# A change to a kernel

A Trainium2 kernel in Tile. Each change is traced through the code before it is run; then its result is given, and at the end why.

## The inputs

From the reference program:

~~~python
D_MODEL = 1024
BATCH = 1
SEQ = 1024
DEPTH = 2
CHUNK = 64
Q_BLOCK = 128
ROPE_THETA = 500000.0
NORM_EPS = 1e-6
N_MIXERS = 2
DA_HEADS = 8
DA_HEAD_DIM = D_MODEL // (2 * DA_HEADS)
DA_ROT = DA_HEAD_DIM // 4
MLA_HEADS = 16
MLA_Q_RANK = 384
MLA_KV_RANK = 256
MLA_NOPE = 64
MLA_ROPE = 32
MLA_V = 64
FFN_HIDDEN = 2816
CONV_WIDTH = 3
N_DA_LAYERS = (DEPTH + N_MIXERS - 1) // N_MIXERS
N_MLA_LAYERS = DEPTH // N_MIXERS
kernel_name = "hybrid_diffattn_mla_convffn"
_drawn_inputs = setup_inputs
def setup_inputs(seed: int = 0) -> dict:
    key = jax.random.key(seed)
    ks = jax.random.split(key, 24)
    f32 = jnp.float32
    def nrm(k, shape, scale):
        return jax.random.normal(k, shape, f32) * scale
    def gain(k, shape):
        return 1.0 + 0.01 * jax.random.normal(k, shape, f32)
    mla_in = MLA_Q_RANK + MLA_KV_RANK + MLA_ROPE
    return {
        "x": jax.random.normal(ks[0], (BATCH, SEQ, D_MODEL), f32),
        "attn_norm_g": gain(ks[1], (DEPTH, D_MODEL)),
        "ffn_norm_g": gain(ks[2], (DEPTH, D_MODEL)),
        "da_w_qkv": nrm(ks[3], (N_DA_LAYERS, D_MODEL, 3 * D_MODEL), D_MODEL ** -0.5),
        "da_lam_q1": nrm(ks[4], (N_DA_LAYERS, DA_HEAD_DIM), 0.1),
        "da_lam_k1": nrm(ks[5], (N_DA_LAYERS, DA_HEAD_DIM), 0.1),
        "da_lam_q2": nrm(ks[6], (N_DA_LAYERS, DA_HEAD_DIM), 0.1),
        "da_lam_k2": nrm(ks[7], (N_DA_LAYERS, DA_HEAD_DIM), 0.1),
        "da_subln_g": gain(ks[8], (N_DA_LAYERS, 2 * DA_HEAD_DIM)),
        "da_w_o": nrm(ks[9], (N_DA_LAYERS, D_MODEL, D_MODEL), D_MODEL ** -0.5),
        "mla_w_in": nrm(ks[10], (N_MLA_LAYERS, D_MODEL, mla_in), D_MODEL ** -0.5),
        "mla_q_norm_g": gain(ks[11], (N_MLA_LAYERS, MLA_Q_RANK)),
        "mla_kv_norm_g": gain(ks[12], (N_MLA_LAYERS, MLA_KV_RANK)),
        "mla_w_uq": nrm(ks[13], (N_MLA_LAYERS, MLA_Q_RANK, MLA_HEADS * (MLA_NOPE + MLA_ROPE)), MLA_Q_RANK ** -0.5),
        "mla_w_ukv": nrm(ks[14], (N_MLA_LAYERS, MLA_KV_RANK, MLA_HEADS * (MLA_NOPE + MLA_V)), MLA_KV_RANK ** -0.5),
        "mla_w_o": nrm(ks[15], (N_MLA_LAYERS, MLA_HEADS * MLA_V, D_MODEL), (MLA_HEADS * MLA_V) ** -0.5),
        "ffn_w_up": nrm(ks[16], (DEPTH, D_MODEL, 2 * FFN_HIDDEN), D_MODEL ** -0.5),
        "ffn_conv_w": nrm(ks[17], (DEPTH, CONV_WIDTH, 2 * FFN_HIDDEN), CONV_WIDTH ** -0.5),
        "ffn_conv_b": nrm(ks[18], (DEPTH, 2 * FFN_HIDDEN), 0.01),
        "ffn_w_down": nrm(ks[19], (DEPTH, FFN_HIDDEN, D_MODEL), FFN_HIDDEN ** -0.5),
        "final_norm_g": gain(ks[20], (D_MODEL,)),
    }
def setup_inputs(seed=0):
    import zlib
    import numpy as np
    out = dict(_drawn_inputs(seed))
    spreads = {}
    factors = {'attn_norm_g': 3.952,
     'ffn_norm_g': 6.366,
     'da_subln_g': 7.177,
     'mla_q_norm_g': 8.0,
     'mla_kv_norm_g': 21.677,
     'ffn_conv_b': 6.612,
     'final_norm_g': 34.883}
    for name, (base, spread) in spreads.items():
        noise = np.random.default_rng([zlib.crc32(name.encode()), seed]).standard_normal(out[name].shape)
        drawn = base * np.exp(spread * noise) if base else spread * noise
        out[name] = __import__('jax').numpy.asarray(drawn.astype(out[name].dtype))
    for name, factor in factors.items():
        out[name] = (out[name] * factor).astype(out[name].dtype)
    return out
~~~

## The kernel

This version passes the check below. Parts that the changes do not touch are left out, as marked.

~~~python
from contextlib import ExitStack
from types import SimpleNamespace
import numpy as np
import concourse.bass as bass
import concourse.tile as tile
from concourse import mybir
from concourse.masks import make_identity
F32 = mybir.dt.float32
F32R = mybir.dt.float32r
AF = mybir.ActivationFunctionType
ALU = mybir.AluOpType
AX = mybir.AxisListType
PSUM = bass.MemoryType.PSUM
DRAM = bass.MemoryType.DRAM
P = 128
S = 1024
D = 1024
NT = S // P
KD = D // P
EPS = 1e-6
NEG = -3.0e38
DA_HEADS = 8
DA_ROT = 16
LAMBDA_INIT = 0.8 - 0.6 * float(np.exp(-0.3 * 0))
MLA_HEADS = 16
Q_RANK = 384
KV_RANK = 256
MLA_ROPE = 32
MLA_SCALE = (64 + 32) ** -0.5
FFN = 2816
NF = FFN // P
def blocks(n, step=512):
    return [(a, min(step, n - a)) for a in range(0, n, step)]
class Ring:
    def __init__(self, k, *places):
        self.k, self.places, self.n = k, places, 0
    def __call__(self, shape, dt=F32):
        place = self.places[self.n % len(self.places)]
        self.n += 1
        return self.k.at(place, shape, dt)
class Trunk:
    def __init__(self, tc, ctx, a):
        self.tc, self.nc, self.ctx, self.a = tc, tc.nc, ctx, a
        pool = lambda name, **kw: ctx.enter_context(tc.tile_pool(name=name, bufs=1, **kw))
        self.const = pool("const")
        self.sm = pool("sm")
        self.mem = pool("mem")
        self.ps = pool("ps", space=PSUM)
        self.dr = pool("dr", space=DRAM)
        self.n = 0
        for kind, count, size in (("s", 14, 2048), ("u", 16, 1024), ("h", 12, 512)):
            for i in range(count):
                self.at(f"{kind}{i}", [P, size])
    def name(self, s):
        self.n += 1
        return f"{s}_{self.n}"
    def t(self, pool, tag, shape, bufs, dt=F32):
        return pool.tile(shape, dt, tag=tag, bufs=bufs, name=self.name(tag))
    def at(self, place, shape, dt=F32):
        if isinstance(place, str):
            return self.t(self.mem, place, shape, 1, dt)
        size = int(np.prod(shape[1:]))
        piece = place[: shape[0], :size]
        if dt != F32:
            piece = piece.bitcast(dt)
        if len(shape) == 3:
            piece = piece.rearrange("p (a b) -> p a b", b=shape[2])
        return piece
    def ring(self, *places):
        return Ring(self, *places)
    def cut(self, place, size=1024):
        tile = self.at(place, [P, 2048])
        return [tile[:, i : i + size] for i in range(0, 2048, size)]
    def stat(self, w=1):
        return self.t(self.sm, f"st{w}", [P, w], 16)
    def big(self):
        return self.t(self.ps, "S", [P, 1024], 2)
    def bank(self, tag="b"):
        return self.t(self.ps, tag, [P, 512], 1 if tag == "u" else 3)
    def mm3(self, out, lh, ll, rh, rl, first, last):
        mm = self.nc.tensor.matmul
        mm(out, lh, rl, start=first, stop=False)
        mm(out, lh, rh, start=False, stop=False)
        mm(out, ll, rh, start=False, stop=last)
    def hi(self, out, src, eng=None):
        if eng is self.nc.vector:
            eng.tensor_copy(out, src)
        else:
            self.nc.scalar.copy(out, src)
    def lo(self, out, src, hi, eng=None):
        (eng or self.nc.vector).tensor_sub(out, src, hi.bitcast(F32))
    def fetch(self, src, w):
        raw = self.raw([P, w])
        self.nc.sync.dma_start(raw, src)
        return raw
    def split(self, place, raw, eng=None):
        w = self.at(place, [P, 2, raw.shape[-1]], F32R)
        self.hi(w[:, 0, :], raw)
        self.lo(w[:, 1, :], raw, w[:, 0, :], eng or self.nc.gpsimd)
        return w[:, 0, :], w[:, 1, :]
    def scale(self, x, s, eng):
        if eng == "A":
            self.nc.scalar.mul(x, x, s)
        else:
            self.nc.gpsimd.tensor_mul(x, x, s.to_broadcast(list(x.shape)))
    def rstd(self, x, junk, n):
        nc = self.nc
        s, r = self.stat(), self.stat()
        nc.scalar.activation(junk, x, AF.Square, accum_out=s)
        nc.vector.tensor_scalar(s, s, 1.0 / n, EPS, ALU.mult, ALU.add)
        nc.gpsimd.tensor_tensor(r, s, self.mhalf, ALU.pow)
        return r
    def rsqrt(self, ring, r, x, scale):
        nc = self.nc
        v, t = ring([P, 512]), ring([P, 512])
        nc.scalar.activation(v, x, AF.Identity, bias=self.eps, scale=scale)
        nc.scalar.activation(t, v, AF.Ln)
        nc.scalar.activation(r, t, AF.Exp, scale=-0.5)
        nc.gpsimd.tensor_mul(t, r, r)
        nc.vector.scalar_tensor_tensor(t, t, -0.5, v, ALU.mult, ALU.mult)
        nc.vector.scalar_tensor_tensor(r, t, 1.5, r, ALU.add, ALU.mult)
    def turn_blocks(self, src, dst):
        n = src.shape[-1] // P
        ps = self.bank()
        for k in range(n):
            self.nc.tensor.transpose(ps[:, k * P : (k + 1) * P], src[:, k * P : (k + 1) * P], self.ident)
        v = ps[:, : n * P].rearrange("p (k s) -> p k s", s=P)
        self.hi(dst(0), v)
        self.lo(dst(1), v, dst(0))
    def gain(self, place, src):
        g = self.at(place, [P, src.shape[-1]])
        self.nc.sync.dma_start(g, src.partition_broadcast(P))
        return g
    def constants(self):
        nc, a = self.nc, self.a
        c = lambda name, shape, dt=F32: self.const.tile(shape, dt, name=name, tag=name)
# ... lines 137 to 164 left out
    def rope(self, ring, acc, cos, sin, half_rot, rows=P):
        nc = self.nc
        r, sw = ring([P, 512]), ring([P, 512])
        swap = [i + half_rot if i < half_rot else i - half_rot if i < 2 * half_rot else i for i in range(32)]
        nc.scalar.copy(r[:rows], acc[:rows])
        nc.vector.stream_shuffle(sw[:rows], acc[:rows], swap)
        nc.gpsimd.tensor_mul(r[:rows], r[:rows], cos[:rows])
        nc.gpsimd.tensor_mul(sw[:rows], sw[:rows], sin[:rows])
        nc.gpsimd.tensor_add(r[:rows], r[:rows], sw[:rows])
        return r
    def turn(self, ring, p, probs):
        out = []
        for g in range(p + 1):
            ps = self.bank()
            which = [(0, 0), (0, 1), (1, 0), (1, 1)] if g < p else [(0, 0), (0, 1), (1, 1)]
            for j, (kb, t) in enumerate(which):
                k = (2 * g + kb) * P
                self.nc.tensor.transpose(ps[:, j * P : (j + 1) * P], probs[t][:, k : k + P], self.ident)
            m = len(which) * P
            x = ring([P, 2, 512], F32R)
            h, l = x[:, 0, :], x[:, 1, :]
            self.hi(h[:, :m], ps[:, :m])
            self.lo(l[:, :m], ps[:, :m], h[:, :m])
            out.append((h, l))
        return out
    @staticmethod
    def key_blocks(p, pt):
        for kb in range(2 * p + 2):
            last = kb == 2 * p + 1
            w = P if last else 2 * P
            yield kb, [x[:, (kb % 2) * 256 : (kb % 2) * 256 + w] for x in pt[kb // 2]], 2 * P - w
    @staticmethod
    def run(gen, n=None):
        while gen and (n is None or n > 0):
            try:
                next(gen[0])
            except StopIteration:
                gen.pop(0)
                continue
            if n is not None:
                n -= 1
    def steps(self, attend, units, prepare, n):
        steps = []
        for t in range(n + 2):
# ... lines 209 to 229 left out
    def diff_attention(self, o_d, prefetch):
        nc, a = self.nc, self.a
        H = [[[self.at(f"s{4 * half + 2 * part + g}", [P, 4, 512], F32R) for g in range(2)] for half in range(2)] for part in range(2)]
        tab = self.at("s12", [P, 2, S])
        self.raw = self.ring(*self.cut("s13"))
        self.w = self.ring("s8", "s9", "s10", "s11")
        R = SimpleNamespace(
            k=self.ring("u0", "u1", "u2"), qh=self.ring("u3", "u4"), v=self.ring("u5", "u6", "u7"),
            P=self.ring("u8", "u9", "u10", "u11", "u12"), pT=self.ring("u13", "u14", "u15"),
# ... lines 239 to 242 left out
        raws = {}
        def fetch_w(h, which):
            if h < DA_HEADS:
                raws[h, which] = self.fetch(a["da_wqkv"][h, which], D)
        def split_w(h, which):
            if h < DA_HEADS:
                raw = raws.pop((h, which))
                w = self.w([P, 2, D], F32R)
                self.hi(w[:, 0, :], raw)
                self.lo(w[:, 1, :], raw, w[:, 0, :], nc.gpsimd)
                heads[h]["w", which] = w[:, 0, :], w[:, 1, :]
        def fetch_x(i):
            x = R.P([P, D])
            nc.sync.dma_start(x, a["x"][i * P : (i + 1) * P, :])
            return x
        def token_tile(i, x):
            r = self.rstd(x, self.big(), D)
            nc.vector.scalar_tensor_tensor(x, x, r, g, ALU.mult, ALU.mult)
            s = slice((i % 4) * P, (i % 4 + 1) * P)
            for kg in range(2):
                self.turn_blocks(x[:, kg * 512 : (kg + 1) * 512], lambda part: H[part][i // 4][kg][:, :, s])
        def unit(h, which, half):
            hd = heads[h]
            return self.da_unit(R, H, hd["w", which], which, half, hd, tab)
        xs = [fetch_x(0)]
        g = self.gain("s11", a["attn_norm_g"][0])
        xs += [fetch_x(1), fetch_x(2)]
        fetch_w(0, 1)
# ... lines 271 to 284 left out
        self.run([unit(0, 0, 0)])
        for i in range(4, NT):
            if i + 3 < NT:
                xs += [fetch_x(i + 3)]
            token_tile(i, xs[i])
        self.run([unit(0, 2, 0)])
        def prepare(t):
            h, p = divmod(t, 4)
            if p == 0:
                split_w(h + 1, 1)
                fetch_w(h + 1, 0)
            if p == 1:
                split_w(h + 1, 0)
                fetch_w(h + 1, 2)
            if p == 2:
                split_w(h + 1, 2)
            if p == 3:
                fetch_w(h + 2, 1)
            if h + 1 == DA_HEADS:
                prefetch()
        def units(t):
            h, p = divmod(t, 4)
            todo = [[(h, 1, 1), (h, 2, 1)], [(h, 0, 1), (h + 1, 1, 0)], [(h + 1, 0, 0)], [(h + 1, 2, 0)]][p]
            return [unit(*u) for u in todo if u[0] < DA_HEADS]
        self.steps(lambda t: DaStep(self, R, *divmod(t, 4), heads, o_d), units, prepare, 4 * DA_HEADS)
    def da_unit(self, R, H, W, which, half, hd, tab):
        nc = self.nc
        acc = self.bank("u")
        for k in range(KD):
# ... lines 314 to 316 left out
            if k == 3:
                yield
        if which == 2:
            v = R.rope([P, 512])
            nc.scalar.copy(v, acc)
            yield
            hd["v"][half] = x = R.v([P, 2, 512], F32R)
            self.turn_blocks(v, lambda part: x[:, part, :].rearrange("p (k s) -> p k s", s=P))
            return
        s = slice(half * 512, (half + 1) * 512)
        r = self.rope(R.rope, acc, tab[:, 0, s], tab[:, 1, s], DA_ROT // 2)
        lo, up = slice(0, 64), slice(64, 128)
        if which == 1:
            hd["k"][half] = k = R.k([P, 2, 512], F32R)
            scale = 64 ** -0.5
            for c, own, other in ((0, lo, up), (1, up, lo)):
                nc.scalar.mul(k[own, c, :], r[own], scale)
                nc.vector.scalar_tensor_tensor(k[other, c, :], r[own], scale, k[own, c, :].bitcast(F32), ALU.mult, ALU.subtract)
        else:
            qh, ql = hd["q"][half] = R.qh([P, 2, 512], F32R), R.ql([P, 512], F32R)
            for c, own, other in ((0, lo, up), (1, up, lo)):
                self.hi(qh[own, c], r[own])
                self.hi(qh[other, c], r[own], nc.vector)
                self.lo(ql[own], r[own], qh[own, c], nc.gpsimd)
    PAIRS = [(q, q + 4) for q in range(4)]
    def project(self, i, ks, W, o_d, os, raw):
        nc = self.nc
        s = slice(i * P, (i + 1) * P)
        o = raw([P, 4, P])
        nc.sync.dma_start(o, o_d[ks[0] : ks[0] + 4, :, s].rearrange("k p s -> p k s"))
        oh, ol = (os([P, 4, P], F32R) for _ in range(2))
        self.hi(oh, o)
        self.lo(ol, o, oh, nc.gpsimd)
        def into(y, b):
            for j, k in enumerate(ks):
                self.mm3(y, oh[:, j, :], ol[:, j, :], W[k][0][:, b : b + 512], W[k][1][:, b : b + 512], j == 0, j == 3)
        return into
    def project_first(self, W, o_d, os, x_src, at, early):
        nc = self.nc
        X = [None] * NT
        for q, pair in enumerate(self.PAIRS):
            for i in pair:
                X[i] = at(q, i)
                nc.sync.dma_start(X[i], x_src[i * P : (i + 1) * P, :])
                into = self.project(i, range(0, 4), W, o_d, os, self.raw)
                if q < early:
                    for b in (0, 512):
                        y = self.bank("u")
                        into(y, b)
                        nc.vector.tensor_add(X[i][:, b : b + 512], X[i][:, b : b + 512], y)
                else:
                    y = self.big()
                    for b in (0, 512):
                        into(y[:, b : b + 512], b)
                    nc.vector.tensor_add(X[i], X[i], y)
        return X
    def project_rest(self, W, o_d, os, X, at, x_d, g, junk, places, nat, more):
        nc = self.nc
        T = {}
        sums = {}
        def operand(name, q):
            if name not in T:
                T[name] = [self.at(place, [P, 4, 512], F32R) for place in places[name]]
            a, b = (X[i] for i in self.PAIRS[q])
            first, rest = slice(0, 512), slice(512, 1024)
            if name in ("B11", "B21", "B22"):
                src = {"B11": a[:, first], "B21": a[:, rest], "B22": b[:, rest]}[name]
            elif name == "T1":
                src = sums[q] = nat([P, 512])
                nc.gpsimd.tensor_sub(src, b[:, first], a[:, first])
            elif name == "T2":
                src = sums[q]
                nc.vector.tensor_sub(src, b[:, rest], src)
            elif name == "T4":
                src = sums[q]
                nc.vector.tensor_sub(src, a[:, rest], src)
            else:
                src = more([P, 512])
                nc.gpsimd.tensor_sub(src, b[:, rest], b[:, first])
            s = slice(q * P, (q + 1) * P)
            self.turn_blocks(src, lambda part: T[name][part][:, :, s])
        def add(i):
            into = self.project(i, range(4, 8), W, o_d, os, self.raw)
            y = self.big()
            for b in (0, 512):
                into(y[:, b : b + 512], b)
            x, X[i] = X[i], at(i, X[i])
            nc.vector.tensor_add(X[i], x, y)
            nc.sync.dma_start(x_d[i * P : (i + 1) * P, :], X[i])
            return self.rstd(X[i], junk, D)
        def norm(i, r):
            nc.vector.scalar_tensor_tensor(X[i], X[i], r, g, ALU.mult, ALU.mult)
        def second(q, r):
            norm(q + 4, r)
            operand("B22", q)
            operand("T1", q)
            if q < 3:
                operand("T3", q)
        r = [None] * 4
        for q in range(4):
            r0 = add(q)
            if 0 < q < 3:
                second(q - 1, r[q - 1])
            r[q] = add(q + 4)
            norm(q, r0)
            operand("B11", q)
            operand("B21", q)
        def more_of(*which):
            return lambda: [operand(*x) for x in which]
        return T, [
            lambda: [second(q, r[q]) for q in (2, 3)], more_of(("T2", 0), ("T2", 1), ("T2", 2)), more_of(("T2", 3), ("T3", 3), ("T4", 0)),
            more_of(("T4", 1), ("T4", 2)), more_of(("T4", 3)),
        ]
    ORDER = [("A11", "B11"), ("S2", "T2"), ("S1", "T1"), ("S3", "T3"), ("A12", "B21"), ("A22", "T4"), ("S4", "B22")]
    ORDER0 = [("A11", "B11"), ("A12", "B21"), ("S1", "T1"), ("S4", "B22"), ("S2", "T2"), ("S3", "T3"), ("A22", "T4")]
    def up(self, layer, T, pl, g_d, late):
        nc, a = self.nc, self.a
        ring, sums = self.ring(*pl.w), self.ring(*pl.sums)
        order = lambda n: (self.ORDER if n >= 7 else self.ORDER0)[n % 7]
        W, raws, made = {}, {}, {}
        made_ready = []
        def prepare(n):
            f = n // 7
            made_ready.append(n)
            if f >= NF:
                return
            if n % 7 == 0:
                raws[f] = [self.fetch(a["ffn_up"][layer, half * NF + f], D) for half in range(2)]
            (gate, val), first, rest = raws[f], slice(0, 512), slice(512, 1024)
            def sum_of(name):
                if (f, name) not in made:
                    x, y, op = {
                        "S1": lambda: (val[:, first], val[:, rest], ALU.add),
                        "S2": lambda: (sum_of("S1"), gate[:, first], ALU.subtract),
                        "S3": lambda: (gate[:, first], val[:, first], ALU.subtract),
                        "S4": lambda: (gate[:, rest], sum_of("S2"), ALU.subtract),
                    }[name]()
                    made[f, name] = sums([P, 512])
                    nc.vector.tensor_tensor(made[f, name], x, y, op)
                return made[f, name]
            name = order(n)[0]
            src = {"A11": gate[:, first], "A12": gate[:, rest], "A22": val[:, rest]}.get(name)
            if src is None:
                src = sum_of(name)
            W[n] = w = ring([P, 2, 512], F32R)
            self.hi(w[:, 0, :], src)
            self.lo(w[:, 1, :], src, w[:, 0, :], nc.gpsimd)
        AHEAD = len(pl.w) - 1
        for n in range(2):
            prepare(n)
        first, rest = slice(0, 512), slice(512, 1024)
        for f in range(NF):
            one, two = self.big(), self.big()
            bank = dict(S1=one[:, first], S3=one[:, rest], A22=two[:, first], S4=two[:, rest])
            u = [self.at(place, [P, S]) for place in pl.u]
            gate, val = u
            add = nc.vector.tensor_add
            for j in range(7):
                n = 7 * f + j
                name, t = order(n)
                w = W.pop(n)
                out = bank.get(name)
                if out is None:
                    out = self.bank()
                for k in range(4):
                    wh, wl = (w[:, part, k * P : (k + 1) * P] for part in range(2))
                    rh, rl = (T[t][part][:, k, :] for part in range(2))
                    self.mm3(out, wh, wl, rh, rl, k == 0, k == 3)
                if name == "A11":
                    nc.scalar.copy(val[:, first], out)
                elif name == "S2":
                    add(gate[:, rest], out, val[:, first])
                elif name == "S3":
                    add(val[:, rest], out, gate[:, rest])
                    add(gate[:, rest], bank["S1"], gate[:, rest])
                elif name == "A12":
                    add(gate[:, first], out, val[:, first])
                elif name == "A22":
                    add(val[:, first], out, val[:, rest])
                    add(val[:, rest], bank["S1"], val[:, rest])
                if j == 6:
                    add(gate[:, rest], bank["S4"], gate[:, rest])
                if late:
                    late.pop(0)()
                upto = n + AHEAD if not late else n + 3
                while len(made_ready) <= upto:
                    prepare(len(made_ready))
            t = [self.at(place, [P, S]) for place in pl.t]
            for half in (1, 0):
                cv = self.conv[layer][:, half * NF + f, :]
                nc.scalar.activation(t[half], u[half], AF.Identity, bias=cv[:, 3:4], scale=cv[:, 2:3])
                nc.vector.scalar_tensor_tensor(t[half][:, 1:], u[half][:, : S - 1], cv[:, 1:2], t[half][:, 1:], ALU.mult, ALU.add)
                nc.vector.scalar_tensor_tensor(t[half][:, 2:], u[half][:, : S - 2], cv[:, 0:1], t[half][:, 2:], ALU.mult, ALU.add)
            nc.scalar.activation(t[0], t[0], AF.Silu)
            nc.vector.tensor_mul(t[0], t[0], t[1])
            nc.scalar.dma_start(g_d[f], t[0])
    def down(self, layer, pl, g_d, x_d, done, ahead):
        nc, a = self.nc, self.a
        ring = self.ring(*pl.down)
        self.raw = self.ring(*pl.first_raw)
        X = []
        bounds = np.cumsum([0] + pl.groups)
        ops = {}
        def load(n):
            ops[n] = []
            for f in range(bounds[n], bounds[n + 1]):
                pair = []
                for src in (g_d[f], a["ffn_down"][layer, f * P : (f + 1) * P, :]):
                    raw = self.fetch(src, D)
                    w = ring([P, 2, D], F32R)
                    self.hi(w[:, 0, :], raw)
                    self.lo(w[:, 1, :], raw, w[:, 0, :], nc.gpsimd)
                    pair.append(w)
                ops[n].append(pair)
        load(0)
        for i in range(NT):
            X.append(self.at(pl.X[i], [P, D]))
            nc.sync.dma_start(X[i], x_d[i * P : (i + 1) * P, :])
        late = []
        for n, size in enumerate(pl.groups):
            if n == 1:
                self.raw = self.ring(*pl.down_raw)
            if n + 1 < len(pl.groups):
                load(n + 1)
            for i in range(NT):
                s = slice(i * P, (i + 1) * P)
                y = self.big()
                for j, (g, w) in enumerate(ops[n]):
                    for b in (slice(0, 512), slice(512, 1024)):
                        self.mm3(y[:, b], g[:, 0, s], g[:, 1, s], w[:, 0, b], w[:, 1, b], j == 0, j == size - 1)
                nc.vector.tensor_add(X[i], X[i], y)
                if n + 1 == len(pl.groups):
                    late.append(done(i, X[i]))
                    if i >= 2:
                        late.pop(0)()
            ahead(n)
        for d in late:
            d()
    PACKS = [[("q", j), ("kv", 2 * j), ("kv", 2 * j + 1)] for j in range(4)] + [[("q", 4), ("q", 5)], [("q", 6)], [("q", 7)]]
    def mla_input(self, W, hts, v_d):
        nc, a = self.nc, self.a
        where = {}
        for (wh, wl), blocks_of in zip(W, self.PACKS):
            off = 0
            for kind, k in blocks_of:
                m = 384 if kind == "q" else 288
                where[kind, k] = wh[:, off : off + m], wl[:, off : off + m]
                off += m
        g = self.gain("u7", a["mla_g"])
        places = iter(["u0", "u1", "u2", "u3", "u12", "u13", "u8", "u9"])
        cq, cq2, ckv = [[], []], [[], []], [[], []]
        for half in range(2):
            for part in range(2):
                cq[part].append(self.at(next(places), [P, 2, 512], F32R))
                ckv[part].append(self.at(next(places), [P, 2, 512], F32R))
                cq2[part].append(self.at(f"h{2 * half + part}", [P, 512], F32R))
        cT = SimpleNamespace(q=lambda part, half, k: cq2[part][half] if k == 2 else cq[part][half][:, k, :],
                             kv=lambda part, half, k: ckv[part][half][:, k, :])
        kp = [self.at(f"h{4 + half}", [MLA_ROPE, 512]) for half in range(2)]
        rope, nats = self.ring("h6", "h7"), self.ring("u10", "u11")
        late = SimpleNamespace()
        def latents(i):
            acc = self.big()
            for k in range(KD):
                for b, m, kind in ((0, 384, "q"), (512, 288, "kv")):
                    wh, wl = where[kind, k]
                    self.mm3(acc[:, b : b + m], hts[i][:, 0, k, :], hts[i][:, 1, k, :], wh, wl, k == 0, k == KD - 1)
            nat = nats([P, 672])
            for b, m, off in ((0, 384, 0), (512, 256, 384)):
                d = nat[:, off : off + m]
                r = self.rstd(acc[:, b : b + m], d, m)
                nc.vector.scalar_tensor_tensor(d, acc[:, b : b + m], r, g[:, off : off + m], ALU.mult, ALU.mult)
            nc.scalar.copy(nat[:, 640:672], acc[:, 768:800])
            return nat
        def turn(i, nat):
            half = i // 4
            s = slice((i % 4) * P, (i % 4 + 1) * P)
            ps = self.bank()
            for j in range(3):
                nc.tensor.transpose(ps[:, j * P : (j + 1) * P], nat[:, j * P : (j + 1) * P], self.ident)
            v = ps.rearrange("p (k s) -> p k s", s=P)
            for dst, src in ((cq, v[:, 0:2]), (cq2, v[:, 2])):
                h, l = (x[half][:, s] if dst is cq2 else x[half][:, :, s] for x in dst)
                self.hi(h, src)
                self.lo(l, src, h)
            ps = self.bank()
            for j in range(2):
                nc.tensor.transpose(ps[:, j * P : (j + 1) * P], nat[:, (3 + j) * P : (4 + j) * P], self.ident)
            nc.tensor.transpose(ps[:MLA_ROPE, 256:384], nat[:, 640:672], self.ident)
            v = ps[:, :256].rearrange("p (k s) -> p k s", s=P)
            self.hi(ckv[0][half][:, :, s], v)
            self.lo(ckv[1][half][:, :, s], v, ckv[0][half][:, :, s])
            nc.scalar.copy(kp[half][:, s], ps[:MLA_ROPE, 256:384])
        def values(i):
            half = i // 4
            s = slice((i % 4) * P, (i % 4 + 1) * P)
            y = self.big()
            for b in (0, 512):
                for k in range(2):
                    ch, cl = (cT.kv(part, half, k)[:, s] for part in range(2))
                    self.mm3(y[:, b : b + 512], ch, cl, late.wv[k][0][:, b : b + 512], late.wv[k][1][:, b : b + 512], k == 0, k == 1)
            vs = self.raw([P, D])
            nc.scalar.copy(vs, y)
            nc.sync.dma_start(v_d[:, :, i].rearrange("h p e -> p h e"), vs.rearrange("p (h e) -> p h e", e=P))
        def rotary(half):
            s = slice(half * 512, (half + 1) * 512)
            r = self.rope(rope, kp[half], late.tab[:, 0, s], late.tab[:, 1, s], MLA_ROPE // 2, MLA_ROPE)
            t = nats([MLA_ROPE, 2, 512], F32R)
            self.hi(t[:, 0, :], r[:MLA_ROPE])
            self.lo(t[:, 1, :], r[:MLA_ROPE], t[:, 0, :], nc.gpsimd)
            for j, k in enumerate(late.kT):
                for r0 in (64, 96):
                    self.hi(k[r0 : r0 + 32, :, s], t, nc.vector if j % 2 else None)
        nat = {}
# ... lines 631 to 646 left out
    def mla_heads(self, cT, kT, v_d, o_d, prefetch):
# ... lines 648 to 650 left out
        W, V, raws = {}, {}, {}
# ... lines 652 to 655 left out
        R = SimpleNamespace(P=self.ring("u4", "u5", "u6", "u7", *more), pT=self.ring("u10", "u11", *spare), o=self.ring("h4", "h5"))
        def fetch_w(p):
            raws["w"] = self.fetch(a["mla_w"][p], D)
        def split_w(p):
            raw = raws["w"]
            w = w_ring([P, 2, D], F32R)
            self.hi(w[:, 0, :], raw)
            self.lo(w[:, 1, :], raw, w[:, 0, :], nc.gpsimd)
            W[p] = w[:, 0, :], w[:, 1, :]
        def fetch_v(p):
            raws["v"] = self.fetch(v_d[p].rearrange("p k e -> p (k e)"), D)
        def split_v(p):
            rv = raws["v"].rearrange("p (k h e) -> p k h e", h=2, e=64)
            V[p] = v = v_ring([P, NT, 2, 2, 64], F32R)
            self.hi(v[:, :, :, 0, :], rv)
            self.lo(v[:, :, :, 1, :], rv, v[:, :, :, 0, :], nc.gpsimd)
# ... lines 672 to 686 left out
        def k_unit(p, half):
            acc = self.bank()
            for k in range(2):
                wh, wl = (w[:, 768 + k * P : 768 + (k + 1) * P] for w in W[p])
                self.mm3(acc, wh, wl, cT.kv(0, half, k), cT.kv(1, half, k), k == 0, k == 1)
            yield
            s = slice(half * 512, (half + 1) * 512)
            for j in range(2):
                k = heads[2 * p + j]["k"] = kT[(2 * p + j) % 4]
                src = acc[j * 64 : j * 64 + 64]
                self.hi(k[0:64, 0, s], src)
                self.lo(k[0:64, 1, s], src, k[0:64, 0, s])
        def pair_units(p):
            return [
                lambda: k_unit(p, 0), lambda: k_unit(p, 1),
                lambda: q_unit(2 * p, 0), lambda: q_unit(2 * p, 1),
                lambda: q_unit(2 * p + 1, 0), lambda: q_unit(2 * p + 1, 1),
            ]
# ... lines 705 to 711 left out
        def prepare(t):
            p, u = divmod(t, 8)
            for at, ahead, f in ((2, 1, fetch_v), (4, 1, split_v), (5, 2, fetch_w), (7, 2, split_w)):
                if u == at and p + ahead < pairs:
                    f(p + ahead)
            if p + 1 == pairs:
                prefetch()
        def units(t):
            p, u = divmod(t, 8)
            if p + 1 == pairs or u > 5:
                return []
            return [pair_units(p + 1)[u]()]
        self.steps(lambda t: MlaStep(self, R, *divmod(t, 4), heads, V, o_d), units, prepare, 4 * MLA_HEADS)
class Step:
    def __init__(self, k, R, h, p, heads):
        self.k, self.R, self.h, self.p, self.hd, self.heads = k, R, h, p, heads[h], heads
        self.l, self.probs = [], []
    def turn(self):
        self.pt = self.k.turn(self.R.pT, self.p, self.probs)
class DaStep(Step):
    def __init__(self, k, R, h, p, heads, o_d):
        super().__init__(k, R, h, p, heads)
        self.dst = o_d[h, :, (p // 2) * 512 : (p // 2 + 1) * 512]
# ... lines 735 to 771 left out
    def weigh(self, j):
        k, nc, l = self.k, self.k.nc, self.l[j]
        p0, p1 = self.probs[j]
        w = k.stat()
        nc.vector.reciprocal(l, l)
        nc.vector.tensor_mul(w, l[:, 1:2], k.neglam)
        k.scale(p0, l[:, 0:1], "P" if self.p < 2 else "A")
        nc.vector.scalar_tensor_tensor(p0, p1, w, p0, ALU.mult, ALU.add)
        self.probs[j] = p0
    def product(self):
        k, nc, p = self.k, self.k.nc, self.p
        cols = slice((p % 2) * 256, (p % 2 + 1) * 256)
        if p % 2 == 0:
            self.hd["o"] = self.R.o([P, 512])
# ... lines 786 to 791 left out
        if p % 2 == 1:
            sq, self.sh, self.sl = (self.R.fin([P, 512], dt) for dt in (F32, F32R, F32R))
            nc.scalar.activation(sq, self.o, AF.Square)
            k.hi(self.sh, sq, nc.vector)
            k.lo(self.sl, sq, self.sh, nc.gpsimd)
    def finish(self):
        k, nc = self.k, self.k.nc
        if self.p % 2 == 0:
            return
        ss = k.bank()
        nc.tensor.matmul(ss, k.ones, self.sl, start=True, stop=False)
        nc.tensor.matmul(ss, k.ones, self.sh, start=False, stop=True)
        r = self.R.fin([P, 512])
        k.rsqrt(self.R.fin, r, ss, 1.0 / P)
        nc.vector.scalar_tensor_tensor(r, self.o, k.g_sub, r, ALU.mult, ALU.mult)
        nc.sync.dma_start(self.dst, r)
class MlaStep(Step):
    def __init__(self, k, R, h, p, heads, V, o_d):
        super().__init__(k, R, h, p, heads)
        self.V = V
        self.dst = o_d[h // 2, (h % 2) * 64 : (h % 2) * 64 + 64, (p // 2) * 512 : (p // 2 + 1) * 512]
    def scores(self, j):
        k, nc = self.k, self.k.nc
        i = 2 * self.p + j
        n = (i + 1) * P
        q, kt = self.hd["q"], self.hd["k"]
        qs = slice(i * P, (i + 1) * P)
        nm, l = k.stat(), k.stat()
        if j == 0 or n > 512:
            self.ps, self.e = k.big(), self.R.P([P, S])
        sc, e = (x[:, :n] if n > 512 else x[:, j * 512 : j * 512 + n] for x in (self.ps, self.e))
        for b, m in blocks(n):
            k.mm3(sc[:, b : b + m], q[:, 0, qs], q[:, 1, qs], kt[:, 0, b : b + m], kt[:, 1, b : b + m], True, True)
# ... lines 825 to 829 left out
    def weigh(self, j):
        nc, l, e = self.k.nc, self.l[j], self.probs[j]
        nc.vector.reciprocal(l, l)
        self.k.scale(e, l[:, 0:1], "P")
    def product(self):
        k, nc, h, p = self.k, self.k.nc, self.h, self.p
        cols = slice((p % 2) * 256, (p % 2 + 1) * 256)
        if p % 2 == 0:
            self.hd["o"] = self.R.o([64, 512])
# ... lines 839 to 848 left out
    def finish(self):
        pass
def kernel_body(tc, a, out):
    with ExitStack() as ctx:
# ... lines 853 to 855 left out
        dram = lambda name, shape: k.dr.tile(shape, F32, name=name)
        o_d = [dram(f"o_d{l}", [KD, P, S]) for l in range(2)]
        v_d = dram("v_d", [KD, P, NT, P])
        x_d = [dram(f"x_d{l}", [S, D]) for l in range(3)]
        g_d = [dram(f"g_d{l}", [NF, P, S]) for l in range(2)]
        units = lambda *ids: [f"u{i}" for i in ids]
        slots = lambda *ids: [f"s{i}" for i in ids]
        halves = lambda *ids: [f"h{i}" for i in ids]
        def prefetcher(w_o, W, places):
            raws = []
            def step():
                while raws:
                    W.append(k.split(places[len(W)], raws.pop(0), nc.vector if len(W) % 2 else None))
                while len(W) + len(raws) < KD and len(raws) < 2:
                    i = len(W) + len(raws)
                    raws.append(k.fetch(w_o[i * P : (i + 1) * P, :], D))
            def finish():
                while raws or len(W) < KD:
                    step()
            return step, finish
        W = []
        step, finish = prefetcher(a["da_w_o"], W, slots(*range(8)))
        k.diff_attention(o_d[0], step)
        finish()
        first = {}
        def at(q, i):
            if i == q:
                first[q] = k.cut(f"s{8 + q}")
            return first[q][i // 4]
        X = k.project_first(W, o_d[0], k.ring(*k.cut("s12", 512)), a["x"], at, 2)
        k.raw = k.ring("u14", "u15")
        pl = SimpleNamespace(
            T=dict(B11=slots(0, 1), B21=slots(2, 3), B22=slots(12, 13), T1=slots(8, 9), T2=slots(10, 11), T3=slots(4, 5), T4=slots(6, 7)),
            w=units(12, 13, 8, 9, 10, 11, 0, 1, 2, 3), sums=halves(9, 10, 11, 4, 5, 6, 7, 8), u=units(4, 5), t=units(6, 7),
            down=slots(0, 1, 10, 11, 8, 9, 4, 5, 2, 3, 6, 7, 12, 13), down_raw=units(14, 15, 5, 6, 7),
            X=units(0, 1, 2, 3, 12, 13, 8, 9), first_raw=units(14, 15, 10, 11), groups=[2, 3, 3, 3, 3, 3, 3, 2],
        )
        T, late = k.project_rest(
            W, o_d[0], k.ring(*halves(0, 1, 2, 3)), X, lambda i, x: k.at(f"u{i}", [P, D]), x_d[0],
            k.gain("u10", a["ffn_norm_g"][0]), k.at("u11", [P, D]), pl.T, k.ring(*halves(4, 5, 6, 7)), k.ring("h8"))
        k.up(0, T, pl, g_d[0], late)
        W_in, hts = [], []
        xn_ring = k.ring("u10", "u11")
        ht_ring = k.ring(*slots(4, 5, 2, 3, 6, 7, 12, 0))
        in_places = slots(10, 11, 8, 9)
        g = [None]
        def ahead(n):
            if n == 0:
                g[0] = k.gain("u4", a["attn_norm_g"][1])
            left = len(pl.groups) - 1 - n
            if left == 2:
                for j in range(4):
                    W_in.append(k.split(in_places[j], k.fetch(a["mla_w_in"][j], 960), nc.vector if j % 2 else None))
            if left == 1:
                k.raw = k.ring("u14", "u15")
                raw = k.fetch(a["mla_w_in"][4][:, :768], 768)
                W_in.append([k.at(place, [P, 768], F32R) for place in ("u5", "u6")])
                k.hi(W_in[4][0], raw)
                k.lo(W_in[4][1], raw, W_in[4][0], nc.gpsimd)
                raw = k.fetch(a["mla_w_in"][5][:, :768], 768)
                for j in range(2):
                    W_in.append([k.at(f"h{8 + 2 * j + part}", [P, 384], F32R) for part in range(2)])
                    k.hi(W_in[-1][0], raw[:, j * 384 : (j + 1) * 384])
                    k.lo(W_in[-1][1], raw[:, j * 384 : (j + 1) * 384], W_in[-1][0])
        def done(i, x):
            nc.sync.dma_start(x_d[1][i * P : (i + 1) * P, :], x)
            xn = xn_ring([P, D])
            r = k.rstd(x, xn, D)
            nc.gpsimd.tensor_mul(xn, x, g[0])
            nc.scalar.mul(xn, xn, r)
            def turn():
                ht = ht_ring([P, 2, KD, P], F32R)
                hts.append(ht)
                for k0 in (0, 4):
                    k.turn_blocks(xn[:, k0 * P : (k0 + 4) * P], lambda part: ht[:, part, k0 : k0 + 4, :])
            return turn
        k.down(0, pl, g_d[0], x_d[0], done, ahead)
        k.raw = k.ring("u14", "u15")
        cT, kT = k.mla_input(W_in, hts, v_d)
        W = []
        step, finish = prefetcher(a["mla_w_o"], W, slots(10, 11, 3, 6, 1, 13, 0, 7))
        k.mla_heads(cT, kT, v_d, o_d[1], step)
        finish()
        places = iter(units(0, 1, 2, 3, 12, 13, 8, 9))
        X = k.project_first(W, o_d[1], k.ring(*halves(0, 1, 2, 3)), x_d[1], lambda q, i: k.at(next(places), [P, D]), 1)
        pl = SimpleNamespace(
            T=dict(B11=slots(8, 9), B21=slots(12, 4), B22=slots(2, 5), T1=slots(10, 11), T2=slots(3, 6), T3=slots(1, 13), T4=slots(0, 7)),
            w=units(6, 7, 10, 11, 4, 5, 8, 9, 0, 1), sums=halves(9, 10, 11, 4, 5, 6, 7, 8), u=units(2, 3), t=units(12, 13),
            down=slots(8, 9, 3, 6, 10, 11, 1, 13, 12, 4, 0, 7, 2, 5), down_raw=units(14, 15, 3, 12, 13),
            X=units(8, 9, 0, 1, 6, 7, 10, 11), first_raw=units(14, 15, 4, 5), groups=[2, 3, 3, 3, 3, 3, 2, 3],
        )
        T, late = k.project_rest(
            W, o_d[1], k.ring(*halves(0, 1, 2, 3)), X, lambda i, x: x, x_d[2],
            k.gain("u4", a["ffn_norm_g"][1]), k.at("u5", [P, D]), pl.T, k.ring(*halves(4, 5, 6, 7)), k.ring("h8"))
        k.up(1, T, pl, g_d[1], late)
        y_ring = k.ring("u4", "u5")
        def ahead(n):
            if n == 0:
                g[0] = k.gain("u2", a["final_g"])
        def done(i, x):
            y = y_ring([P, D])
            r = k.rstd(x, y, D)
            nc.vector.scalar_tensor_tensor(y, x, r, g[0], ALU.mult, ALU.mult)
            nc.sync.dma_start(out[i * P : (i + 1) * P, :], y)
            return lambda: None
        k.down(1, pl, g_d[1], x_d[2], done, ahead)
def rope_table(rot):
    inv = np.float32(500000.0) ** (-np.arange(0, rot, 2, dtype=np.float32) / np.float32(rot))
    ang = np.arange(S, dtype=np.float32)[:, None] * inv[None, :].astype(np.float32)
    return np.cos(ang).astype(np.float32), np.sin(ang).astype(np.float32)
def layouts(x, attn_norm_g, ffn_norm_g, da_w_qkv, da_lam_q1, da_lam_k1, da_lam_q2, da_lam_k2,
            da_subln_g, da_w_o, mla_w_in, mla_q_norm_g, mla_kv_norm_g, mla_w_uq, mla_w_ukv,
            mla_w_o, ffn_w_up, ffn_conv_w, ffn_conv_b, ffn_w_down, final_norm_g):
    c = np.ascontiguousarray
    tok = lambda t: t.reshape(NT, P, -1)
    a = {"x": c(x[0]), "attn_norm_g": attn_norm_g, "ffn_norm_g": ffn_norm_g}
    w = da_w_qkv[0].reshape(KD, P, 3, DA_HEADS, P)
    a["da_wqkv"] = c(w.transpose(3, 2, 1, 0, 4).reshape(DA_HEADS, 3, P, D))
    a["lam"] = c(np.stack([da_lam_q1[0], da_lam_k1[0], da_lam_q2[0], da_lam_k2[0]]))
# ... lines 975 to 977 left out
    w = mla_w_in[0].reshape(KD, P, 672)
    block = {"q": lambda k: w[k, :, :384], "kv": lambda k: w[k, :, 384:]}
    packs = [np.concatenate([block[kind](k) for kind, k in pack], axis=-1) for pack in Trunk.PACKS[:4]]
    packs += [np.concatenate([block["q"](k) for k in pair], axis=-1) for pair in ((4, 5), (6, 7))]
    a["mla_w_in"] = c(np.stack([np.pad(x, ((0, 0), (0, 960 - x.shape[-1]))) for x in packs]))
    a["mla_w_o"] = c(mla_w_o[0])
# ... lines 984 to 990 left out
    a["mla_wuv"] = c(kv[..., 64:].reshape(KV_RANK, D))
    up = ffn_w_up.reshape(2, KD, P, 2 * NF, P)
    a["ffn_up"] = c(up.transpose(0, 3, 2, 1, 4).reshape(2, 2 * NF, P, D))
    a["ffn_down"] = ffn_w_down
    cv = np.concatenate([ffn_conv_w, ffn_conv_b[:, None, :]], axis=1).reshape(2, 4, 2 * NF, P)
    a["conv"] = c(cv.transpose(0, 3, 2, 1))
    a["final_g"] = final_norm_g
# ... lines 998 to 1002 left out
    a["rope_da"] = c(np.tile(tab, (1, 2, 1)).transpose(1, 0, 2))
# ... lines 1004 to 1008 left out
def kernel(**inputs):
# ... lines 1010 to 1013 left out
    for name, v in layouts(**{k: np.asarray(v) for k, v in inputs.items()}).items():
        arrays[f"in_{name}"] = v
        aps[name] = nc.dram_tensor(f"in_{name}", v.shape, mybir.dt.from_np(v.dtype), kind="ExternalInput").ap()
    out = nc.dram_tensor("out", (S, D), F32, kind="ExternalOutput").ap()
# ... lines 1018 to 1022 left out
~~~

## The check

Each version is built for the chip and then run in the instruction-level simulator with its race detector on. The run must end, and the outputs must be finite and agree with the reference within bounds. A version can fail by a data race, a semaphore race, a deadlock, NaN or inf, wrong values, a read of memory that it has not written, or a refusal by the build. The simulator fills memory that was never written with NaN and refuses most reads of bytes that still belong to an earlier tile. Tile gives a tile its slot at its first write; tiles of one tag take their slots in the order in which the code first writes them, while other ready work may be reordered; a deadlock over slots is found when the kernel is built. The race detector takes semaphore waits and drains, with what follows from them, as order. Queue order serves between TensorE's matmuls and transposes, except in the row-tile case below; on another engine it does not order a compute instruction's write after an earlier compute instruction's read, whatever the distance. It also counts as data races, when nothing orders them, two engines on one PSUM bank and 32-partition quadrant, reads included; two matmuls from different row tiles of one tiling mode into one bank and quadrant; and two Pool instructions in which different Q7 cores both read or both write the same 16 partitions, the cores being counted from each operand's start partition. A wait on an engine's compute instruction covers its earlier compute instructions. Most reads of SBUF or PSUM bytes last written under another tensor's name are refused, padding included.

## Change 1, to the kernel above

~~~diff
--- before.py
+++ after.py
@@ -374,62 +374,83 @@
         nc = self.nc
         T = {}
         sums = {}
-        def operand(name, q):
+        first, rest = slice(0, 512), slice(512, 1024)
+        def sub(name, q, eng):
+            a, b = (X[i] for i in self.PAIRS[q])
+            if name == "T1":
+                sums[q] = nat([P, 512])
+                eng.tensor_sub(sums[q], b[:, first], a[:, first])
+            elif name == "T2":
+                eng.tensor_sub(sums[q], b[:, rest], sums[q])
+            elif name == "T4":
+                eng.tensor_sub(sums[q], a[:, rest], sums[q])
+            else:
+                sums["T3", q] = more([P, 512])
+                eng.tensor_sub(sums["T3", q], b[:, rest], b[:, first])
+        def turn(name, q):
             if name not in T:
                 T[name] = [self.at(place, [P, 4, 512], F32R) for place in places[name]]
             a, b = (X[i] for i in self.PAIRS[q])
-            first, rest = slice(0, 512), slice(512, 1024)
-            if name in ("B11", "B21", "B22"):
-                src = {"B11": a[:, first], "B21": a[:, rest], "B22": b[:, rest]}[name]
-            elif name == "T1":
-                src = sums[q] = nat([P, 512])
-                nc.gpsimd.tensor_sub(src, b[:, first], a[:, first])
-            elif name == "T2":
+            src = {"B11": a[:, first], "B21": a[:, rest], "B22": b[:, rest], "T3": sums.get(("T3", q))}.get(name)
+            if src is None:
                 src = sums[q]
-                nc.vector.tensor_sub(src, b[:, rest], src)
-            elif name == "T4":
-                src = sums[q]
-                nc.vector.tensor_sub(src, a[:, rest], src)
-            else:
-                src = more([P, 512])
-                nc.gpsimd.tensor_sub(src, b[:, rest], b[:, first])
             s = slice(q * P, (q + 1) * P)
             self.turn_blocks(src, lambda part: T[name][part][:, :, s])
-        def add(i):
-            into = self.project(i, range(4, 8), W, o_d, os, self.raw)
-            y = self.big()
-            for b in (0, 512):
-                into(y[:, b : b + 512], b)
+        v, gp = nc.vector, nc.gpsimd
+        def norm(i):
+            nc.vector.scalar_tensor_tensor(X[i], X[i], r.pop(i), g, ALU.mult, ALU.mult)
+            if i >= 4:
+                sub("T1", i - 4, v if i == 7 else gp)
+        def turns(*which):
+            for x in which:
+                turn(*x)
+        def half(n):
+            if n < 2:
+                return
+            i = tiles[n - 2]
+            q = i % 4
+            if i < 4:
+                turns(("B11", q), ("B21", q))
+                if q:
+                    turns(("B22", q - 1))
+            else:
+                turns(("T1", q))
+                sub("T2", q, gp)
+                if q == 0:
+                    sub("T3", q, gp)
+        tiles = [i for pair in self.PAIRS for i in pair]
+        r = {}
+        ready = self.project(tiles[0], range(4, 8), W, o_d, os, self.raw)
+        region = self.tc.manual_schedule(engines={mybir.EngineType.PE, mybir.EngineType.DVE})
+        region.__enter__()
+        for n, i in enumerate(tiles):
+            into, y = ready, self.big()
+            into(y[:, :512], 0)
+            half(n)
+            if n + 1 < NT:
+                ready = self.project(tiles[n + 1], range(4, 8), W, o_d, os, self.raw)
+            into(y[:, 512:], 512)
             x, X[i] = X[i], at(i, X[i])
             nc.vector.tensor_add(X[i], x, y)
             nc.sync.dma_start(x_d[i * P : (i + 1) * P, :], X[i])
-            return self.rstd(X[i], junk, D)
-        def norm(i, r):
-            nc.vector.scalar_tensor_tensor(X[i], X[i], r, g, ALU.mult, ALU.mult)
-        def second(q, r):
-            norm(q + 4, r)
-            operand("B22", q)
-            operand("T1", q)
-            if q < 3:
-                operand("T3", q)
-        r = [None] * 4
-        for q in range(4):
-            r0 = add(q)
-            if 0 < q < 3:
-                second(q - 1, r[q - 1])
-            r[q] = add(q + 4)
-            norm(q, r0)
-            operand("B11", q)
-            operand("B21", q)
-        def more_of(*which):
-            return lambda: [operand(*x) for x in which]
-        return T, [
-            lambda: [second(q, r[q]) for q in (2, 3)], more_of(("T2", 0), ("T2", 1), ("T2", 2)), more_of(("T2", 3), ("T3", 3), ("T4", 0)),
-            more_of(("T4", 1), ("T4", 2)), more_of(("T4", 3)),
+            r[i] = self.rstd(X[i], junk, D)
+            if n >= 1:
+                norm(tiles[n - 1])
+        turns(("B11", 3), ("B21", 3))
+        for q in (1, 2):
+            sub("T3", q, gp)
+        late = [
+            (lambda: turns(("B22", 2)), lambda: norm(7)),
+            (lambda: turns(("T1", 3), ("B22", 3)), lambda: [sub("T2", 3, v), sub("T3", 3, gp)]),
+            (lambda: turns(("T2", 0), ("T2", 1), ("T2", 2)), lambda: [sub("T4", q, gp) for q in range(3)]),
+            (lambda: turns(("T2", 3), ("T3", 0), ("T3", 1)), lambda: sub("T4", 3, v)),
+            (lambda: turns(("T3", 2), ("T3", 3), ("T4", 0)), lambda: None),
+            (lambda: turns(("T4", 1), ("T4", 2), ("T4", 3)), lambda: None),
         ]
+        return T, late, region
     ORDER = [("A11", "B11"), ("S2", "T2"), ("S1", "T1"), ("S3", "T3"), ("A12", "B21"), ("A22", "T4"), ("S4", "B22")]
     ORDER0 = [("A11", "B11"), ("A12", "B21"), ("S1", "T1"), ("S4", "B22"), ("S2", "T2"), ("S3", "T3"), ("A22", "T4")]
-    def up(self, layer, T, pl, g_d, late):
+    def up(self, layer, T, pl, g_d, late, region):
         nc, a = self.nc, self.a
         ring, sums = self.ring(*pl.w), self.ring(*pl.sums)
         order = lambda n: (self.ORDER if n >= 7 else self.ORDER0)[n % 7]
@@ -482,6 +503,8 @@
                     wh, wl = (w[:, part, k * P : (k + 1) * P] for part in range(2))
                     rh, rl = (T[t][part][:, k, :] for part in range(2))
                     self.mm3(out, wh, wl, rh, rl, k == 0, k == 3)
+                now, then = late.pop(0) if late else (lambda: None, lambda: None)
+                now()
                 if name == "A11":
                     nc.scalar.copy(val[:, first], out)
                 elif name == "S2":
@@ -496,8 +519,9 @@
                     add(val[:, rest], bank["S1"], val[:, rest])
                 if j == 6:
                     add(gate[:, rest], bank["S4"], gate[:, rest])
-                if late:
-                    late.pop(0)()
+                then()
+                if n == 6:
+                    region.__exit__(None, None, None)
                 upto = n + AHEAD if not late else n + 3
                 while len(made_ready) <= upto:
                     prepare(len(made_ready))
@@ -885,15 +909,15 @@
         X = k.project_first(W, o_d[0], k.ring(*k.cut("s12", 512)), a["x"], at, 2)
         k.raw = k.ring("u14", "u15")
         pl = SimpleNamespace(
-            T=dict(B11=slots(0, 1), B21=slots(2, 3), B22=slots(12, 13), T1=slots(8, 9), T2=slots(10, 11), T3=slots(4, 5), T4=slots(6, 7)),
-            w=units(12, 13, 8, 9, 10, 11, 0, 1, 2, 3), sums=halves(9, 10, 11, 4, 5, 6, 7, 8), u=units(4, 5), t=units(6, 7),
+            T=dict(B11=slots(0, 1), B21=slots(2, 3), B22=slots(8, 9), T1=slots(12, 13), T2=slots(10, 11), T3=slots(4, 5), T4=slots(6, 7)),
+            w=units(12, 13, 8, 9, 10, 11, 0, 1, 2, 3), sums=halves(9, 10, 11, 3, 4, 5, 6, 7), u=units(4, 5), t=units(6, 7),
             down=slots(0, 1, 10, 11, 8, 9, 4, 5, 2, 3, 6, 7, 12, 13), down_raw=units(14, 15, 5, 6, 7),
             X=units(0, 1, 2, 3, 12, 13, 8, 9), first_raw=units(14, 15, 10, 11), groups=[2, 3, 3, 3, 3, 3, 3, 2],
         )
-        T, late = k.project_rest(
+        T, late, region = k.project_rest(
             W, o_d[0], k.ring(*halves(0, 1, 2, 3)), X, lambda i, x: k.at(f"u{i}", [P, D]), x_d[0],
-            k.gain("u10", a["ffn_norm_g"][0]), k.at("u11", [P, D]), pl.T, k.ring(*halves(4, 5, 6, 7)), k.ring("h8"))
-        k.up(0, T, pl, g_d[0], late)
+            k.gain("u10", a["ffn_norm_g"][0]), k.at("u11", [P, D]), pl.T, k.ring(*halves(4, 5, 6, 7)), k.ring(*halves(8, 0, 1, 2)))
+        k.up(0, T, pl, g_d[0], late, region)
         W_in, hts = [], []
         xn_ring = k.ring("u10", "u11")
         ht_ring = k.ring(*slots(4, 5, 2, 3, 6, 7, 12, 0))
@@ -940,14 +964,14 @@
         X = k.project_first(W, o_d[1], k.ring(*halves(0, 1, 2, 3)), x_d[1], lambda q, i: k.at(next(places), [P, D]), 1)
         pl = SimpleNamespace(
             T=dict(B11=slots(8, 9), B21=slots(12, 4), B22=slots(2, 5), T1=slots(10, 11), T2=slots(3, 6), T3=slots(1, 13), T4=slots(0, 7)),
-            w=units(6, 7, 10, 11, 4, 5, 8, 9, 0, 1), sums=halves(9, 10, 11, 4, 5, 6, 7, 8), u=units(2, 3), t=units(12, 13),
+            w=units(6, 7, 10, 11, 4, 5, 8, 9, 0, 1), sums=halves(9, 10, 11, 3, 4, 5, 6, 7), u=units(2, 3), t=units(12, 13),
             down=slots(8, 9, 3, 6, 10, 11, 1, 13, 12, 4, 0, 7, 2, 5), down_raw=units(14, 15, 3, 12, 13),
             X=units(8, 9, 0, 1, 6, 7, 10, 11), first_raw=units(14, 15, 4, 5), groups=[2, 3, 3, 3, 3, 3, 2, 3],
         )
-        T, late = k.project_rest(
+        T, late, region = k.project_rest(
             W, o_d[1], k.ring(*halves(0, 1, 2, 3)), X, lambda i, x: x, x_d[2],
-            k.gain("u4", a["ffn_norm_g"][1]), k.at("u5", [P, D]), pl.T, k.ring(*halves(4, 5, 6, 7)), k.ring("h8"))
-        k.up(1, T, pl, g_d[1], late)
+            k.gain("u4", a["ffn_norm_g"][1]), k.at("u5", [P, D]), pl.T, k.ring(*halves(4, 5, 6, 7)), k.ring(*halves(8, 0, 1, 2)))
+        k.up(1, T, pl, g_d[1], late, region)
         y_ring = k.ring("u4", "u5")
         def ahead(n):
             if n == 0:
~~~

### Trace

1. The diff, hunk by hunk.
- `project_rest`: `operand` becomes `sub` (subtraction) and `turn` (transposes). The loop runs over `tiles` = 0,4,1,5,2,6,3,7, with `half(n)` between a tile's two column halves. A `manual_schedule` region over PE and DVE opens. `late` has six (now, then) pairs.
- `up`: `now()` runs after a product's matmuls, before its adds; `then()` runs after the adds; the region closes at n = 6.
- Layer 0: B22 moves to s8,s9 and T1 to s12,s13; `sums` gets h3 in place of h8; `more` becomes h8,h0,h1,h2.
- Layer 1: the same `sums` and `more`; T places unchanged.

2. Are the operands computed before they are transposed? n=1 runs `norm(0)`. n=2 turns B11 0 and B21 0, then runs `norm(4)` and `sub("T1",0)`. n=3 turns T1 0, then subtracts T2 0 and T3 0. n=4 turns B11 1, B21 1 and B22 0. n=7 turns T1 2 and subtracts T2 2. After the loop come B11 3, B21 3 and subtractions T3 1 and T3 2. `norm(7)` with T1 3 is in `late[0]`'s `then`; T1 3 is turned at n=1. Each `r.pop(i)` follows its `r[i]`, and each `sums["T3", q]` exists before its turn (the last at n=1, turned at n=4). Signs are as in the removed code: T2 = b.rest − T1, T4 = a.rest − T2.

3. Is each T complete before `up` uses it? ORDER0 uses B11, B21, T1, B22, T2, T3, T4 at n = 0..6. B11 and B21 end before `up`; T1 and B22 at n=1, used at 2 and 3; T2 at n=3, used at 4; T3 at n=4, used at 5; T4 at n=5, used at 6. Each `now()` precedes the next n's matmuls, so no partly written operand is read.

4. Layer 0's moved places. s8 holds old X[0],X[4] and s9 holds X[1],X[5]. The last read is the add of tile 5 at n=3; B22's first turn is n=4. s12 was `project_first`'s `os`, and s13 its raw; `k.raw` has moved to u14,u15. T1's first write at n=3 waits only on earlier work. T2 in s10,s11 starts after tile 7's add. T3 and T4 in s4..s7 follow W[4..7]'s last matmuls at n=7.

5. `more` shares h0,h1,h2 with `os`. Two `os` tiles go to each projection: tile number 6 gets h0,h1 and number 7 gets h2,h3. T3 0 takes h8; T3 1 and T3 2 take h0 and h1 after the loop, when number 6's matmuls are already written; T3 3 takes h2 in `late[1]`, after number 7. `ready` for n+1 is made before the second half of n, but uses the other pair. No tag is claimed ahead of a reader that must follow it on an ordered engine.

6. `sums` in `up`: f=0 makes S1 h9, S2 h10, S4 h11, S3 h3. S3 comes with `prepare(5)` at n=2, after h3's matmuls. f=1 starts with `prepare(8)`: S1 h4, S2 h5, then h6,h7. When? After n=4 one `late` entry remains, so `upto`=7; at n=5 `late` is empty and `upto`=14. T4 0 is turned at n=4 and T4 1..3 in n=5's `now`, so the h4..h7 readers precede these DVE writes.

7. W ring, layer 0: u10 (g) is W[4], prepared at n=1, after `norm(7)` at n=0. u0 (X[0]) is W[6], prepared at n=3; T4 0 reads it at n=2. u3 is W[9] at n=5, T4 3 at n=3. `val`,`gate` = u5,u4, whose last reads (T3 1, B22 0) are earlier. W[10..14] at n=5 reuse W[0..4], already multiplied.

8. Layer 1: X[0],X[4],X[1],X[5],X[2],X[6],X[3],X[7] are u0,u1,u2,u3,u12,u13,u8,u9. W[6] in u8 is at n=3 after `sub("T4",3,v)` in that n's `then`. W[4] in u4 is g, at n=1. But `gate` is u2 = X[1]. Its first write is n=1's `add(gate[:, first], out, val[:, first])`, on ordered DVE, while X[1] is read by `sub("T4",1,gp)` at n=2. Does this close a cycle?

9. Following it: the A12 add needs u2, hence Pool's T4 1, which needs T2 1's transposes to have read `sums[1]`. On PE before those stand T1 3 and B22 3, S1's matmuls and T2 0. S1 needs T1 complete (its `lo` on DVE is before the A12 add), W[2] (`prepare(2)` at n=0) and the `big` slot freed by an add in the loop. T2 0 and T2 1 need two "b" banks while A12's holds the third: T1 3's and B22 3's are freed by their `lo`, in `now`, before the A12 add. So both transposes can run. T4 0 and T4 1 are on Pool, outside the region, and need no later DVE work. X[1] is released and the add goes on. T2 2 waits for a bank, but T4 1 does not depend on it. This holds where a bank comes from whichever is free; a fixed rotation would give T2 0 the A12 bank and lock. Slots come from a free pool, so the chain ends.

10. Other bank pressure: n=4 writes S2's bank, then T3 2, T3 3, T4 0, with three banks and S2's add after all the `lo`s on DVE. T4 0 takes T3 2's bank after its `lo`, which is earlier in DVE order. n=5 repeats this with S3. In the loop `half(n)` needs three at most and its `lo`s precede the add. `y` alternates two "S" slots, each freed by the add two passes earlier; `one` and `two` are first written at n=2 and n=3 in that order.

11. DVE order inside the loop: add n, the statistic of n (after ACT's Square), then `norm` of n−1, whose Pool `pow` depends on older DVE work only. T1 3 is subtracted on DVE before its transposes at n=1; T2 3 there after them; T4 3 after T2 3's turn. No wait points backwards.

12. Races: Pool subtractions are SBUF only, over all 128 partitions, so no core touches another's rows. Transposes and matmuls use full row tiles. In-place writes to `sums` after PE reads are dependencies of tracked tiles, and SBUF growth is nil since all places exist already.

13. Omitted lines: parts of `mla_heads`, `constants`, `kernel` and other functions; none holds the changed code. Whether a region spanning two methods is accepted is builder behaviour.

14. Weighing: no fault is found. The riskiest new access is layer 1's first write to `gate` in u2 under fixed DVE order; `sub("T4", q, gp)` on Pool, with two banks left for T2 0 and T2 1, closes it. The forecast is a pass, with a slot deadlock as the main doubt.

Verdict before the run: it passes the check (chance of passing: 71 in 100).

### Result

The version passed the check.

## Why change 1 passed

A near version deadlocked:

~~~text
DeadlockException: Deadlock detected!
Tile u14_1190_5993 (needed by I-5994, InstDMACopy from kernel.py::94) is waiting for a slot of tag 'u14' of pool 'mem' (bufs=1); all of that tag's slots are held by u14_1150_5790.
Tile u15_1191_5995 (needed by I-5996, InstDMACopy from kernel.py::94) is waiting for a slot of tag 'u15' of pool 'mem' (bufs=1); all of that tag's slots are held by u15_1151_5792.
Tile h4_1176_5912 (needed by I-5913, InstTensorTensor from kernel.py::476) is waiting for a slot of tag 'h4' of pool 'mem' (bufs=1); all of that tag's slots are held by h4_1097_5500.
[cut]
~~~

From that version to this one:

~~~diff
--- before.py
+++ after.py
@@ -911,5 +911,5 @@
         pl = SimpleNamespace(
             T=dict(B11=slots(0, 1), B21=slots(2, 3), B22=slots(8, 9), T1=slots(12, 13), T2=slots(10, 11), T3=slots(4, 5), T4=slots(6, 7)),
-            w=units(12, 13, 10, 11, 0, 1, 2, 3, 4, 5), sums=halves(9, 10, 11, 4, 5, 6, 7, 8), u=units(8, 9), t=units(6, 7),
+            w=units(12, 13, 8, 9, 10, 11, 0, 1, 2, 3), sums=halves(9, 10, 11, 3, 4, 5, 6, 7), u=units(4, 5), t=units(6, 7),
             down=slots(0, 1, 10, 11, 8, 9, 4, 5, 2, 3, 6, 7, 12, 13), down_raw=units(14, 15, 5, 6, 7),
             X=units(0, 1, 2, 3, 12, 13, 8, 9), first_raw=units(14, 15, 10, 11), groups=[2, 3, 3, 3, 3, 3, 3, 2],
@@ -965,5 +965,5 @@
         pl = SimpleNamespace(
             T=dict(B11=slots(8, 9), B21=slots(12, 4), B22=slots(2, 5), T1=slots(10, 11), T2=slots(3, 6), T3=slots(1, 13), T4=slots(0, 7)),
-            w=units(6, 7, 4, 5, 0, 1, 2, 3, 8, 9), sums=halves(9, 10, 11, 4, 5, 6, 7, 8), u=units(10, 11), t=units(12, 13),
+            w=units(6, 7, 10, 11, 4, 5, 8, 9, 0, 1), sums=halves(9, 10, 11, 3, 4, 5, 6, 7), u=units(2, 3), t=units(12, 13),
             down=slots(8, 9, 3, 6, 10, 11, 1, 13, 12, 4, 0, 7, 2, 5), down_raw=units(14, 15, 3, 12, 13),
             X=units(8, 9, 0, 1, 6, 7, 10, 11), first_raw=units(14, 15, 4, 5), groups=[2, 3, 3, 3, 3, 3, 2, 3],
~~~

The easiest place to break is the fourth entry of `sums`. The DVE and PE orders are fixed by `manual_schedule`. In f=0 the ring is taken by S1, S2, S4, S3, so S3, made by `prepare(5)` at n=2, takes the fourth place.

In the near version that place was `h4`, which holds `sums[0]`. Its last reader is the T4 0 transpose in `late[4]` at n=4. DVE therefore stops at S3's `nc.vector.tensor_tensor`. Behind it in DVE order stands T2 3's `lo` (n=3). The n=4 product needs T2, and the T4 0 transpose follows that product on PE: a cycle. This fits `h4_1176_5912`, needed by an `InstTensorTensor` and held by `h4_1097_5500`; the holder is `sums[0]`, since the `nat` ring `halves(4, 5, 6, 7)` puts it there and no other tile is written in `h4` between it and S3. The waits on `u14` and `u15` are likely consequences, since the next raws need S3 and A22 to have read the old ones.

`sums=halves(9, 10, 11, 3, 4, 5, 6, 7)` gives S3 `h3`, an `os` place whose matmuls precede `up`. `h4` comes next at `prepare(8)`, n=5, after T4 0's transposes. The rule, a slot freed only after its last reader under a fixed engine order, comes from the code and the message. The other edits to `w` and `u` were not run alone.

On a chip. No chip run of this version is shown, and a pass in the simulator leaves that open.

The trace in hindsight. Step 6 decided it: it places S3 in h3 at `prepare(5)`, n=2, and puts f=1's h4 to h7 at n=5, after T4's transposes. It stated the safe order but did not describe the cycle that h4 would give. Steps 8 and 9 close the other tight place, layer 1's `gate` in u2, by bank count. Recounted, one sentence is false: step 10's "n=5 repeats this with S3". S3 is in `bank` as `one[:, rest]`, so its product takes no "b" bank, and at n=5 only T4 1, T4 2 and T4 3 need the three banks. The error overstates the bank pressure and does not change the forecast. Step 9's doubt about fixed bank rotation and step 13's about a region spanning two methods rested on builder behaviour; the pass settles both for this build. Step 14 ranked `gate` as riskiest; the near run shows `sums` was at least as tight.

To carry over. When engine order is fixed over a region that interleaves old readers with new writers, take each ring entry in creation order and check that its old tile's last reader does not stand behind work that the waiting engine must still do.
